# A change to a kernel

A Trainium2 kernel in Tile. Each change is traced through the code before it is run; then its result is given, and at the end why.

## The inputs

From the reference program:

~~~python
D_MODEL = 2048
BATCH = 1
SEQ = 512
DEPTH = 1
CHUNK = 64
N_META = 16
HEAD_DIM = 128
D_ATTN = D_MODEL // 2
ATTN_HEADS = D_ATTN // HEAD_DIM
POOL_WINDOWS = (2, 4, 8, 16)
N_POOL_GROUPS = len(POOL_WINDOWS)
D_POOL = D_MODEL // 2
POOL_GROUP_DIM = D_POOL // N_POOL_GROUPS
D_FF = 11 * D_MODEL // 4
CONV_WIDTH = 3
Q_BLOCK = 128
EPS = 1e-6
SPLIT_SIZES = (D_ATTN, D_ATTN, D_ATTN, ATTN_HEADS, D_POOL, D_MODEL, D_MODEL)
SPLIT_IDX = tuple(int(i) for i in np.cumsum(SPLIT_SIZES)[:-1])
D_IN = sum(SPLIT_SIZES)
F_OFF = 3 * D_ATTN
kernel_name = 'hybrid_fox_pool_convffn'
_drawn_inputs = setup_inputs
def setup_inputs(seed: int = 0) -> dict:
    key = jax.random.key(seed)
    ks = jax.random.split(key, 18)
    f32 = jnp.float32
    nrm = lambda k, shape, s: jax.random.normal(k, shape, f32) * s
    gain = lambda k, n: jnp.ones((DEPTH, n), f32) + nrm(k, (DEPTH, n), 0.02)
    b_in = nrm(ks[4], (DEPTH, D_IN), 0.02)
    f_bias = jax.random.uniform(ks[5], (DEPTH, ATTN_HEADS), f32, 1.0, 5.0)
    b_in = b_in.at[:, F_OFF:F_OFF + ATTN_HEADS].add(f_bias)
    return {
        'x': nrm(ks[0], (BATCH, SEQ, D_MODEL), 1.0),
        'meta_tokens': nrm(ks[1], (N_META, D_MODEL), 1.0),
        'mix_pre_g': gain(ks[2], D_MODEL),
        'w_in': nrm(ks[3], (DEPTH, D_MODEL, D_IN), D_MODEL ** -0.5),
        'b_in': b_in,
        'w_attn_o': nrm(ks[6], (DEPTH, D_ATTN, D_MODEL), D_ATTN ** -0.5),
        'pool_w': nrm(ks[7], (DEPTH, N_POOL_GROUPS, POOL_GROUP_DIM, POOL_GROUP_DIM), POOL_GROUP_DIM ** -0.5),
        'pool_scale': jnp.ones((DEPTH, D_POOL), f32) + nrm(ks[8], (DEPTH, D_POOL), 0.1),
        'w_pool_o': nrm(ks[9], (DEPTH, D_POOL, D_MODEL), D_POOL ** -0.5),
        'w_out': nrm(ks[10], (DEPTH, D_MODEL, D_MODEL), D_MODEL ** -0.5),
        'mix_post_g': gain(ks[11], D_MODEL),
        'ffn_pre_g': gain(ks[12], D_MODEL),
        'w_ffn_up': nrm(ks[13], (DEPTH, D_MODEL, 2 * D_FF), D_MODEL ** -0.5),
        'ffn_conv_w': nrm(ks[14], (DEPTH, CONV_WIDTH, 2 * D_FF), CONV_WIDTH ** -0.5),
        'ffn_conv_b': nrm(ks[15], (DEPTH, 2 * D_FF), 0.02),
        'w_ffn_down': nrm(ks[16], (DEPTH, D_FF, D_MODEL), D_FF ** -0.5),
        'ffn_post_g': gain(ks[17], D_MODEL),
    }
def setup_inputs(seed=0):
    import zlib
    import numpy as np
    out = dict(_drawn_inputs(seed))
    spreads = {}
    factors = {'mix_pre_g': 2.981,
     'mix_post_g': 3.519,
     'ffn_pre_g': 3.493,
     'ffn_conv_b': 3.475,
     'ffn_post_g': 4.884}
    for name, (base, spread) in spreads.items():
        noise = np.random.default_rng([zlib.crc32(name.encode()), seed]).standard_normal(out[name].shape)
        drawn = base * np.exp(spread * noise) if base else spread * noise
        out[name] = __import__('jax').numpy.asarray(drawn.astype(out[name].dtype))
    for name, factor in factors.items():
        out[name] = (out[name] * factor).astype(out[name].dtype)
    return out
~~~

## The kernel

This version passes the check below.

~~~python
from contextlib import ExitStack
import concourse.bass as bass
import concourse.tile as tile
from concourse import mybir
from concourse._compat import with_exitstack
F32 = mybir.dt.float32
F32R = mybir.dt.float32r
AF = mybir.ActivationFunctionType
OP = mybir.AluOpType
AX = mybir.AxisListType
PSUM = bass.MemoryType.PSUM
DRAM = bass.MemoryType.DRAM
RAW, HI, LO = 5, 4, 4
P = 128
D = 2048
KT = D // P
META = 16
SEQ = 512
L = META + SEQ
T0 = META - 2
NT = L - T0
NA = 258
NB = 256
HB = T0 + NA
H = 8
DFF = 5632
FT = DFF // P
GRP = 4
NG = FT // GRP
EPS = 1e-6
NEG = -1e30
SCALE = P ** -0.5
C_BIN = 0
C_G = [64, 80, 96, 112]
C_W = 128
C_B = C_W + 3 * 88
C_PS = C_B + 88
C_BF = C_PS + 8
C_N = C_BF + 1
def f32(ap):
    return ap.bitcast(F32)
@with_exitstack
def block(ctx, tc, xT, win, wf, wao, wpw, wpo, wout, wup, wdn, consts, out):
    nc = tc.nc
    ctx.enter_context(tc.manual_schedule())
    act, dve, pool, pe = nc.scalar, nc.vector, nc.gpsimd, nc.tensor
    cp = ctx.enter_context(tc.tile_pool(name="const", bufs=1))
    fp = ctx.enter_context(tc.tile_pool(name="act", bufs=70))
    wp = ctx.enter_context(tc.tile_pool(name="wts", bufs=2))
    sp = ctx.enter_context(tc.tile_pool(name="small", bufs=4))
    pp = ctx.enter_context(tc.tile_pool(name="psum", bufs=2, space=PSUM))
    dp = ctx.enter_context(tc.tile_pool(name="dram", bufs=1, space=DRAM))
    def F(name, dt=F32, n=L):
        return fp.tile([P, n], dt, name=name, tag="F")
    def mm_ps(name):
        return pp.tile([P, 1024], F32, name=name, tag="mm", bufs=3)
    def s_ps(name):
        return pp.tile([P, 512], F32, name=name, tag="s", bufs=2)
    cs = cp.tile([P, C_N], F32, name="cs")
    def col(i, n=1):
        return cs[:, i:i + n]
    order = []
    for h in range(H):
        order += [("in", h), ("in", 8 + h), ("in", 16 + h)]
    LAG = 4
    for i in range(16 + LAG):
        if i < 16:
            order.append(("in", 32 + i))
        if i >= LAG and (i - LAG) % 2 == 0:
            order.append(("ao", (i - LAG) // 2))
    order += [("in", 24 + j) for j in range(8)]
    LAG2 = 2
    for i in range(16 + LAG2):
        if i < 16:
            order.append(("in", 48 + i))
        if i == 0:
            order.append(("pw",))
        if i >= LAG2 and (i - LAG2) % 2 == 0:
            order.append(("po", (i - LAG2) // 2))
    order += [("out", i) for i in range(16)] * 2
    NH = 5
    ups = lambda f0, f1: [("up", s * FT + f) for f in range(f0, f1) for s in (0, 1)]
    order += ups(0, NH) * 2
    for g in range(NG):
        if g + 1 < NG:
            order += ups(max(NH, (g + 1) * GRP), (g + 2) * GRP)
        order += [("dn", g, m) for m in range(4)]
    srcs = {
        "in": lambda m: win[m], "ao": lambda c: wao[c], "pw": lambda: wpw, "po": lambda c: wpo[c],
        "out": lambda m: wout[m], "up": lambda m: wup[m], "dn": lambda g, m: wdn[g, m],
    }
    raws, ready = [], []
    at = {"load": 0, "conv": 0, "use": 0}
    NL = 2 * len(order)
    def load_next():
        n = at["load"]
        if n < NL:
            key = order[n // 2]
            raw = wp.tile([P, 1024], F32, name="wraw", tag="wraw", bufs=RAW)
            c = 1024 * (n % 2)
            nc.sync.dma_start(raw, srcs[key[0]](*key[1:])[:, c:c + 1024])
            raws.append(raw)
            at["load"] += 1
    def convert_next(copy=act.copy):
        n = at["conv"]
        if n < NL - 8:
            if n == at["load"]:
                load_next()
            raw = raws[n]
            raws[n] = None
            hi = wp.tile([P, 1024], F32R, name="whi", tag="whi", bufs=HI)
            lo = wp.tile([P, 1024], F32R, name="wlo", tag="wlo", bufs=LO)
            copy(hi, raw)
            dve.tensor_tensor(lo, raw, f32(hi), op=OP.subtract)
            ready.append((hi, lo))
            at["conv"] += 1
    def weights(*key, ahead=1):
        n = at["use"]
        assert order[n] == key, (order[n], key)
        at["use"] += 1
        while at["conv"] < min(NL - 8, 2 * n + 2 + (2 if ahead else -1)):
            convert_next()
        while at["load"] < min(NL, 2 * n + 2 + 2 * ahead + RAW):
            load_next()
        def w(t):
            if t >= 8 and ahead:
                while at["conv"] < min(NL - 8, 2 * n + 5):
                    convert_next()
            c = P * (t % 8)
            hi, lo = ready[2 * n + t // 8]
            return hi[:, c:c + P], lo[:, c:c + P]
        return w
    def last_weights(i):
        at["quarter"] = at.get("quarter", 2 * NL - 2 * 4 * 2)
        while at["quarter"] < min(2 * NL, 2 * NL - 16 + i + 5):
            q = at["quarter"]
            raw = raws[q // 2][:, 512 * (q % 2):512 * (q % 2 + 1)]
            hi, lo = F("dh", F32R, 512), F("dl", F32R, 512)
            split(raw, hi, lo)
            last_w.append((hi, lo))
            at["quarter"] += 1
            while at["load"] < min(NL, q // 2 + 1 + RAW):
                load_next()
        return last_w[i]
    last_w = []
    class Side:
        def __init__(self):
            self.gens, self.wait = [], 0.0
        def add(self, gen):
            self.gens.append(gen)
        def tick(self, us):
            if self.gens:
                self.wait -= us
            while self.gens and self.wait <= 0:
                try:
                    self.wait += next(self.gens[0])
                except StopIteration:
                    self.gens.pop(0)
        def finish(self):
            while self.gens:
                self.wait = 0.0
                self.tick(0.0)
    side = Side()
    def split(src, hi, lo):
        act.copy(hi, src)
        dve.tensor_tensor(lo, src, f32(hi), op=OP.subtract)
    def mm3(parts, nk, w, x):
        us = sum(3 * (xs.stop - xs.start) / 2330.0 for _, xs in parts)
        for k in range(nk):
            wh, wl = w(k)
            xh, xl = x(k)
            for j, (a, b) in enumerate(((wh, xh), (wh, xl), (wl, xh))):
                for po, xs in parts:
                    pe.matmul(po, a, b[:, xs], start=k == 0 and j == 0, stop=k == nk - 1 and j == 2)
            side.tick(us)
    ones = cp.tile([P, P], F32, name="ones")
    pool.memset(ones, 1.0)
    ident = cp.tile([P, P], F32, name="ident")
    pool.affine_select(ident, ones, [[1, P]], OP.is_equal, 0.0, base=0, channel_multiplier=-1)
    def rstd_from(accs, dst, n, ps=None):
        if ps is None:
            ps, c0 = s_ps("ps_rs"), 0
            parts = [(slice(0, n), slice(0, n))]
        else:
            c0, parts = 248, FULL
        for po, c in parts:
            for j, t in enumerate(accs):
                pe.matmul(ps[:, po], ones, t[:, c], start=j == 0, stop=j == len(accs) - 1)
        a, s = F("rs_a", n=n), F("rs_s", n=n)
        dve.tensor_scalar(a, ps[:, c0:c0 + n], 1.0 / D, EPS, op0=OP.mult, op1=OP.add)
        act.activation(s, a, AF.Sqrt)
        dve.reciprocal(dst, s)
        dve.tensor_tensor(s, a, dst, op=OP.mult)
        dve.scalar_tensor_tensor(s, s, -0.5, dst, op0=OP.mult, op1=OP.mult)
        dve.scalar_tensor_tensor(dst, s, 1.5, dst, op0=OP.add, op1=OP.mult)
    FULL = [(slice(248, 512), slice(0, 264)), (slice(512, 776), slice(264, 528))]
    TAIL = [(slice(254, 512), slice(T0, HB)), (slice(512, 768), slice(HB, L))]
    wfr = cp.tile([P, KT * H + KT], F32, name="wfr")
    xr = [F("xr") for _ in range(KT)]
    nc.sync.dma_start(wfr, wf)
    for k in range(KT):
        nc.sync.dma_start(xr[k], xT[k])
        if k in (1, 7, 13, 15):
            load_next()
        if k == 2:
            nc.sync.dma_start(cs, consts)
    warm = sp.tile([P, 1], F32, name="warm", bufs=1)
    dve.memset(warm, 0.0)
    act.activation(warm, warm, AF.Identity)
    wf_s2 = [wp.tile([P, 8, P], F32R, name="wf_s", tag="wlo", bufs=LO) for _ in range(2)]
    wfr3 = wfr[:, :KT * H].rearrange("p (k m) -> p k m", m=H)
    dve.memset(f32(wf_s2[0]), 0.0)
    pool.memset(f32(wf_s2[1]), 0.0)
    def split_f(t):
        src = wfr3[:, 8 * t:8 * t + 8]
        act.copy(wf_s2[t][:, :, 0:H], src)
        dve.tensor_tensor(wf_s2[t][:, :, 32:32 + H], src, f32(wf_s2[t][:, :, 0:H]), op=OP.subtract)
    xh = [F("xh", F32R) for _ in range(KT)]
    xl = [F("xl", F32R) for _ in range(KT)]
    xacc = [F("acc"), F("acc")]
    sq = {}
    def square_sum(k):
        if k >= 2:
            (pool if k % 2 else dve).tensor_tensor(xacc[k % 2], xacc[k % 2], sq.pop(k), op=OP.add)
    pf, pq = [s_ps("pf"), s_ps("pf")], mm_ps("pq")
    w_f = lambda k: wf_s2[k // 8][:, k % 8]
    w_q = None
    for k in range(KT):
        g = wfr[:, KT * H + k:KT * H + k + 1]
        if k == 0:
            split_f(0)
        act.activation(xh[k], xr[k], AF.Identity, scale=g)
        dve.scalar_tensor_tensor(xl[k], xr[k], g, f32(xh[k]), op0=OP.mult, op1=OP.subtract)
        if k == 1:
            w_q = weights("in", 0, ahead=0)
            split_f(1)
        if k < 2:
            act.activation(xacc[k], xr[k], AF.Square)
        else:
            sq[k] = F("sq")
            if k % 2:
                pool.tensor_tensor(sq[k], xr[k], xr[k], op=OP.mult)
            else:
                act.activation(sq[k], xr[k], AF.Square)
        if k >= 3:
            square_sum(k - 3)
        for j, b in enumerate((xh, xl)):
            for po, xs in zip(pf, (slice(0, 264), slice(264, L))):
                pe.matmul(po[:, :264], w_f(k), b[k][:, xs], start=k == 0 and j == 0, stop=k == KT - 1 and j == 1)
        for kk in ((), (0, 1))[k == 1] if k < 2 else (k,):
            for j, (a, b) in enumerate(((0, xh), (0, xl), (1, xh))):
                for po, xs in TAIL:
                    pe.matmul(pq[:, po], w_q(kk)[a], b[kk][:, xs], start=kk == 0 and j == 0,
                              stop=kk == KT - 1 and j == 2)
        if k == 7:
            convert_next()
    for k in range(KT - 3, KT):
        square_sum(k)
    pq = pq[:, 254:768]
    rstd = cp.tile([P, L], F32, name="rstd")
    c_dram = dp.tile([H, L], F32, name="c_dram")
    ccol = cp.tile([P, 4, H], F32, name="ccol")
    ccol2 = cp.tile([2, H], F32, name="ccol2")
    cmeta = cp.tile([2, H, META], F32, name="cmeta")
    def norm_x():
        yield 7.0
        rstd_from(xacc, rstd, L, mm_ps("ps_rs"))
    def forget():
        fx, fa, fb, fc = (F(n)[:H] for n in ("fx", "fa", "fb", "fc"))
        for e in range(2):
            c = slice(264 * e, 264 * e + 264)
            act.copy(fa[:, c], pf[e][32:32 + H, :264])
            dve.tensor_tensor(fx[:, c], fa[:, c], pf[e][:H, :264], op=OP.add)
        dve.tensor_tensor(fx, fx, rstd[:H], op=OP.mult)
        act.activation(fx, fx, AF.Identity, bias=cs[:H, C_BF:C_BF + 1])
        act.activation(fa, fx, AF.Abs)
        yield 2.0
        act.activation(fa, fa, AF.Exp, scale=-1.0)
        dve.tensor_scalar(fb, fa, 1.0, None, op0=OP.add)
        act.activation(fc, fb, AF.Ln)
        yield 2.0
        dve.tensor_scalar(fb, fb, -1.0, None, op0=OP.add)
        dve.tensor_tensor(fa, fa, fb, op=OP.subtract)
        dve.tensor_tensor(fc, fc, fa, op=OP.add)
        dve.scalar_tensor_tensor(fx, fx, 0.0, fc, op0=OP.min, op1=OP.subtract)
        yield 2.0
        cur, nxt = fx, fa
        sh = 1
        while sh < L:
            dve.tensor_copy(nxt[:, :sh], cur[:, :sh])
            dve.tensor_tensor(nxt[:, sh:], cur[:, sh:], cur[:, :L - sh], op=OP.add)
            cur, nxt = nxt, (fb if nxt is fa else fa)
            sh *= 2
            yield 2.0
        nc.gpsimd.dma_start(c_dram, cur)
        nc.gpsimd.dma_start(cmeta, c_dram[:, :META].unsqueeze(0).to_broadcast([2, H, META]))
        yield 12.0
        pc = s_ps("pc")
        for i in range(4):
            pe.transpose(pc[:, 8 * i:8 * i + 8], cur[:, META + P * i:META + P * (i + 1)], ident[:H, :H])
        dve.tensor_copy(ccol, pc[:, :32].rearrange("p (i h) -> p i h", h=H))
        pc2 = s_ps("pc2")
        pe.transpose(pc2[:2, :H], cur[:, T0:META], ident[:H, :H])
        dve.tensor_copy(ccol2, pc2[:2, :H])
    def proj(name, w, full):
        ps = mm_ps(name)
        parts = FULL if full else TAIL
        mm3([(ps[:, po], xs) for po, xs in parts], KT, w, lambda k: (xh[k], xl[k]))
        return ps[:, 248:776] if full else ps[:, 254:768]
    vmeta = cp.tile([P, H, META], F32, name="vmeta")
    ah, al = [None] * H, [None] * H
    s2 = cp.tile([2, H, META], F32, name="s2")
    def qkv(h):
        r = {}
        def evac(nm, base, full, ps):
            cols = slice(0, L) if full else slice(T0, L)
            b = col(C_BIN + base + h)
            t = F("t_" + nm)
            dve.tensor_tensor(t[:, cols], ps, rstd[:, cols], op=OP.mult)
            if nm == "v":
                act.activation(t, t, AF.Identity, bias=b)
                r["v"] = t
                dve.tensor_copy(vmeta[:, h, :], t[:, :META])
            else:
                hi, lo = F(nm + "h", F32R), F(nm + "l", F32R)
                act.activation(hi[:, cols], t[:, cols], AF.Identity, bias=b)
                dve.scalar_tensor_tensor(lo[:, cols], t[:, cols], b, f32(hi[:, cols]), op0=OP.add, op1=OP.subtract)
                r[nm] = (hi, lo)
        todo = []
        for nm, base, full in (("q", 0, False), ("k", 8, True), ("v", 16, True)):
            if h == 0 and nm == "q":
                todo.append((nm, base, full, pq))
                continue
            todo.append((nm, base, full, proj("p" + nm, weights("in", base + h), full)))
            if h == 0 and nm == "k":
                side.finish()
                side.add(forget())
            for e in todo:
                evac(*e)
            todo = []
        return r
    def crow_load(h):
        crow = F("crow")
        nc.gpsimd.dma_start(crow, c_dram[h:h + 1, :].to_broadcast([P, L]))
        return crow
    def normalise(s, st, nk):
        dve.reciprocal(st[:, 3:4], st[:, 2:3])
        dve.tensor_scalar(s[:, :nk], s[:, :nk], st[:, 3:4], None, op0=OP.mult)
    def attention(h, r):
        crow = crow_load(h)
        yield 3.0
        qh, ql = r["q"]
        kh, kl = r["k"]
        vT = r["v"]
        vh, vl = F("vh", F32R, SEQ), F("vl", F32R, SEQ)
        vmh = sp.tile([META, P], F32R, name="vmh", bufs=2)
        vml = sp.tile([META, P], F32R, name="vml", bufs=2)
        pv = s_ps("pv")
        for j in range(4):
            pe.transpose(pv[:, P * j:P * (j + 1)], vT[:, META + P * j:META + P * (j + 1)], ident)
        split(pv, vh, vl)
        pvm = s_ps("pvm")
        pe.transpose(pvm[:META, :P], vT[:, :META], ident)
        split(pvm[:META, :P], vmh, vml)
        yield 2.0
        p2 = s_ps("p2")
        for j, (a, b) in enumerate(((qh, kh), (qh, kl), (ql, kh))):
            pe.matmul(p2[:, :256], a[:, T0:T0 + P], b[:, :256], start=j == 0, stop=j == 2)
        dve.tensor_copy(s2[:, h, :], p2[:2, :META])
        yield 1.5
        probs = [None] * 4
        for i in (3, 2, 1, 0):
            q0 = META + P * i
            nk = q0 + P
            dd = F("dd")
            act.activation(dd[:, :nk], crow[:, :nk], AF.Identity, scale=-1.0, bias=ccol[:, i, h:h + 1])
            pool.affine_select(dd[:, q0:nk], dd[:, q0:nk], [[-1, P]], OP.is_ge, NEG, base=0, channel_multiplier=1)
            if i < 3:
                ps = s_ps("ps")
                parts = [(ps[:, :max(nk, 256)], slice(0, max(nk, 256)))]
                pss = ps[:, :nk]
            else:
                ps = mm_ps("ps3")
                parts = [(ps[:, po], xs) for po, xs in FULL]
                pss = ps[:, 248:776]
            for j, (a, b) in enumerate(((qh, kh), (qh, kl), (ql, kh))):
                for po, xs in parts:
                    pe.matmul(po, a[:, q0:nk], b[:, xs], start=j == 0, stop=j == 2)
            s = F("s")
            dve.scalar_tensor_tensor(s[:, :nk], pss, SCALE, dd[:, :nk], op0=OP.mult, op1=OP.add)
            st = sp.tile([P, 4], F32, name="st", bufs=6)
            dve.reduce_max(st[:, 0:1], s[:, :nk], axis=AX.X)
            dve.tensor_scalar(st[:, 1:2], st[:, 0:1], -1.0, None, op0=OP.mult)
            act.activation(s[:, :nk], s[:, :nk], AF.Exp, bias=st[:, 1:2], accum_out=st[:, 2:3])
            probs[i] = (s, st, nk)
            yield 2.6
            if i < 3:
                normalise(*probs[i + 1])
        normalise(*probs[0])
        yield 2.5
        pth, ptl = [None] * 4, [None] * 4
        for j in (3, 2, 1, 0):
            pt = (s_ps if j % 2 else mm_ps)("pt")
            for i in range(j, 4):
                pe.transpose(pt[:, P * i:P * (i + 1)], probs[i][0][:, META + P * j:META + P * (j + 1)], ident)
            hi, lo = F("pth", F32R, SEQ), F("ptl", F32R, SEQ)
            if j == 3:
                pool.memset(f32(hi[:, 256:384]), 0.0)
                pool.memset(f32(lo[:, 256:384]), 0.0)
            split(pt[:, P * j:512], hi[:, P * j:], lo[:, P * j:])
            pth[j], ptl[j] = hi, lo
            yield 1.4
        pm = s_ps("pm")
        for i in range(4):
            pe.transpose(pm[:META, P * i:P * (i + 1)], probs[i][0][:, :META], ident)
        mh, ml = F("pth", F32R, SEQ), F("ptl", F32R, SEQ)
        split(pm[:META], mh[:META], ml[:META])
        yield 3.0
        pa = s_ps("pa")
        steps = [(vmh, vml, mh[:META], ml[:META], 0)]
        for j in range(4):
            c = slice(P * j, P * (j + 1))
            steps.append((vh[:, c], vl[:, c], pth[j], ptl[j], min(P * j, 256)))
        for n, (a, b, c, d, q0) in enumerate(steps):
            for j, (u, w) in enumerate(((a, c), (a, d), (b, c))):
                pe.matmul(pa[:, q0:], u, w[:, q0:], start=n == 0 and j == 0, stop=n == 4 and j == 2)
        ah[h], al[h] = F("ah", F32R), F("al", F32R)
        split(pa, ah[h][:, META:], al[h][:, META:])
        yield 0
    def meta_queries():
        d2 = cp.tile([2, H, META], F32, name="d2")
        dve.tensor_tensor(d2, ccol2.unsqueeze(2).to_broadcast([2, H, META]), cmeta, op=OP.subtract)
        dve.scalar_tensor_tensor(s2, s2, SCALE, d2, op0=OP.mult, op1=OP.add)
        pool.affine_select(s2, s2, [[0, H], [-1, META]], OP.is_ge, NEG, base=T0, channel_multiplier=1)
        m2 = cp.tile([2, H], F32, name="m2")
        z2 = cp.tile([2, H], F32, name="z2")
        dve.reduce_max(m2, s2, axis=AX.X)
        dve.tensor_tensor(s2, s2, m2.unsqueeze(2).to_broadcast([2, H, META]), op=OP.subtract)
        act.activation(s2, s2, AF.Exp)
        dve.reduce_sum(z2, s2, axis=AX.X)
        dve.reciprocal(z2, z2)
        dve.tensor_tensor(s2, s2, z2.unsqueeze(2).to_broadcast([2, H, META]), op=OP.mult)
        mask = cp.tile([P, H, 2], F32, name="mask")
        m1 = cp.tile([P, H, 2], F32, name="m1")
        on = ones[:, :16].rearrange("p (h q) -> p h q", q=2)
        pool.affine_select(m1, on, [[-META, H], [0, 2]], OP.is_ge, 0.0, base=0, channel_multiplier=1)
        pool.affine_select(mask, m1, [[META, H], [0, 2]], OP.is_ge, 0.0, base=META - 1, channel_multiplier=-1)
        yield 4.0
        pt = s_ps("pt2")
        pe.transpose(pt[:, :2], s2.rearrange("q h k -> q (h k)"), ident[:2, :2])
        bd = cp.tile([P, H, 2], F32, name="bd")
        dve.tensor_tensor(bd, pt[:, :2].unsqueeze(1).to_broadcast([P, H, 2]), mask, op=OP.mult)
        vm = cp.tile([P, P], F32, name="vm")
        pvm = s_ps("pvm2")
        pe.transpose(pvm[:, :P], vmeta.rearrange("p h k -> p (h k)"), ident)
        dve.tensor_copy(vm, pvm[:, :P])
        yield 4.0
        pa = s_ps("pa2")
        pe.matmul(pa[:, :16], vm, bd.rearrange("p h q -> p (h q)"), start=True, stop=True)
        for h in range(H):
            split(pa[:, 2 * h:2 * h + 2], ah[h][:, T0:META], al[h][:, T0:META])
        yield 0
    def last_attention(h, r):
        yield from attention(h, r)
        yield from meta_queries()
    side.add(norm_x())
    for h in range(H):
        r = qkv(h)
        side.add(attention(h, r) if h < H - 1 else last_attention(h, r))
    def gate(name, m):
        return gate_act(proj(name, weights("in", m), False), m)
    def gate_act(ps, m):
        t = F("gt")
        dve.tensor_tensor(t[:, T0:], ps, rstd[:, T0:], op=OP.mult)
        act.activation(t[:, T0:], t[:, T0:], AF.Sigmoid, bias=col(C_BIN + m))
        return t
    def half_proj(name, w, i, xs_h, xs_l):
        ps = mm_ps(name)
        mm3([(ps[:, po], xs) for po, xs in TAIL], 8, lambda k: w(8 * (i % 2) + k), lambda k: (xs_h[k], xs_l[k]))
        return ps[:, 254:768]
    mp, sig = [], {}
    for i in range(16 + LAG):
        if i < 16:
            sig[i] = gate("pga", 32 + i)
        if i >= LAG:
            j = i - LAG
            if j == 0:
                side.finish()
            if j % 2 == 0:
                w = weights("ao", j // 2)
            ps = half_proj("pao", w, j, ah, al)
            m = sig.pop(j)
            dve.tensor_tensor(m[:, T0:], m[:, T0:], ps, op=OP.mult)
            mp.append(m)
    yh, yl = [], []
    dh, dl = {}, {}
    def pool_out(g, w):
        for a in range(2):
            ps = mm_ps("py")
            mm3([(ps[:, po], xs) for po, xs in TAIL], 2, lambda k: w(4 * g + 2 * a + k),
                lambda k: (dh[2 * g + k], dl[2 * g + k]))
            s = col(C_PS + 2 * g + a)
            hi, lo = F("yh", F32R), F("yl", F32R)
            act.activation(hi[:, T0:], ps[:, 254:768], AF.Identity, scale=s)
            dve.scalar_tensor_tensor(lo[:, T0:], ps[:, 254:768], s, f32(hi[:, T0:]), op0=OP.mult, op1=OP.subtract)
            yh.append(hi)
            yl.append(lo)
    for j in range(8):
        ps = proj("pu", weights("in", 24 + j), True)
        u, d = F("u"), F("d")
        win_ = 2 << (j // 2)
        dve.tensor_tensor(u, ps, rstd, op=OP.mult)
        act.activation(u, u, AF.Identity, bias=col(C_BIN + 24 + j))
        a, sh, v = u, 1, 0
        while sh < win_:
            b = F("us")
            if win_ < 16:
                v += sh
                dve.tensor_tensor(b[:, v:], a[:, v:], a[:, v - sh:L - sh], op=OP.add)
            else:
                dve.tensor_copy(b[:, :sh], a[:, :sh])
                dve.tensor_tensor(b[:, sh:], a[:, sh:], a[:, :L - sh], op=OP.add)
            a, sh = b, sh * 2
        dve.scalar_tensor_tensor(d[:, T0:], a[:, T0:], 1.0 / win_, u[:, T0:], op0=OP.mult, op1=OP.subtract)
        if win_ == 16:
            dve.scalar_tensor_tensor(d[:, T0:T0 + 1], a[:, T0:T0 + 1], 1.0 / (T0 + 1), u[:, T0:T0 + 1],
                                     op0=OP.mult, op1=OP.subtract)
        dh[j], dl[j] = F("dh", F32R), F("dl", F32R)
        split(d[:, T0:], dh[j][:, T0:], dl[j][:, T0:])
    HALF = [(0, NA, T0), (NA, NB, HB)]
    mh, ml = [None] * KT, [None] * KT
    def split_m(e, ks):
        o, n, c = HALF[e]
        for k in ks:
            if e == 0:
                mh[k], ml[k] = F("mh", F32R), F("ml", F32R)
            split(mp[k][:, c:c + n], mh[k][:, c:c + n], ml[k][:, c:c + n])
    for i in range(16 + LAG2):
        if i < 16:
            ps = proj("pgp", weights("in", 48 + i), False)
            if i == 0:
                w = weights("pw")
                for g in range(4):
                    pool_out(g, w)
            sig[i] = gate_act(ps, 48 + i)
        if i >= LAG2:
            j = i - LAG2
            if j % 2 == 0:
                w = weights("po", j // 2)
            ps = half_proj("ppo", w, j, yh, yl)
            t = sig.pop(j)
            dve.tensor_tensor(t[:, T0:], t[:, T0:], ps, op=OP.mult)
            dve.tensor_tensor(mp[j][:, T0:], mp[j][:, T0:], t[:, T0:], op=OP.add)
        if i >= 16:
            split_m(0, range(14) if i == 16 else (14, 15))
    def split_m_later():
        for k in range(KT):
            yield 1.0
            split_m(1, [k])
    side.add(split_m_later())
    r_dram = dp.tile([KT, P, SEQ], F32, name="r_dram")
    hb = [[], []]
    rs2 = rstd[:, T0:]
    def mixer_out(e):
        o, n, c = HALF[e]
        mix = []
        acc = F("acc2")
        for i in range(KT):
            w = weights("out", i)
            ps = s_ps("pw")
            mm3([(ps[:, :n], slice(c, c + n))], KT, w, lambda k: (mh[k], ml[k]))
            t = F("mix", n=NA)
            act.copy(t[:, :n], ps[:, :n])
            mix.append(t)
            if i == 0:
                act.activation(acc[:, :n], ps[:, :n], AF.Square)
            else:
                sq = F("sq2", n=NA)
                act.activation(sq[:, :n], ps[:, :n], AF.Square)
                dve.tensor_tensor(acc[:, :n], acc[:, :n], sq[:, :n], op=OP.add)
        return mix, acc
    def mixer_norm(e, mix, acc, pace):
        o, n, c = HALF[e]
        yield 4.0
        rs1, acc2 = F("rs1", n=NA), F("acc3", n=NA)
        xs = [None] * (KT + 3)
        def x_load(i):
            if i < KT:
                xs[i] = F("x2", n=NA)
                nc.sync.dma_start(xs[i][:, :n], xT[i][:, c:c + n])
        for i in range(3):
            x_load(i)
        rstd_from([acc], rs1[:, :n], n)
        rows = []
        for i in range(KT + 2):
            yield pace
            if i < KT:
                t = mix[i]
                dve.scalar_tensor_tensor(t[:, :n], t[:, :n], col(C_G[1] + i), rs1[:, :n], op0=OP.mult, op1=OP.mult)
            if i >= 2:
                p, hl, g, sq = rows[i - 2]
                dve.scalar_tensor_tensor(hl[:, NA:NA + n], p[:, :n], g, f32(hl[:, :n]), op0=OP.mult, op1=OP.subtract)
                if i > 2:
                    pool.tensor_tensor(acc2[:, :n], acc2[:, :n], sq[:, :n], op=OP.add)
                rows[i - 2] = None
            if i < KT:
                pool.tensor_tensor(t[:, :n], t[:, :n], xs[i][:, :n], op=OP.add)
                xs[i] = None
                x_load(i + 3)
                rows.append((t, F("h2", F32R, 516), col(C_G[2] + i), F("sq3", n=NA) if i else acc2))
                s = max(c, META)
                nc.sync.dma_start(r_dram[i][:, s - META:c + n - META], t[:, s - c:n])
            if 1 <= i <= KT:
                p, hl, g, sq = rows[i - 1]
                act.activation(hl[:, :n], p[:, :n], AF.Identity, scale=g)
                act.activation(sq[:, :n], p[:, :n], AF.Square)
                hb[e].append(hl)
        yield 3.0
        rstd_from([acc2], rs2[:, o:o + n], n)
    st = mixer_out(0)
    side.finish()
    side.add(mixer_norm(0, *st, 4.3))
    st = mixer_out(1)
    side.finish()
    side.add(mixer_norm(1, *st, 2.1))
    yacc = [None] * KT
    def combine(zg, zv, f, acts):
        v, g = F("cv", n=SEQ), F("cv", n=SEQ)
        ms = ((zg, g, f), (zv, v, FT + f))
        for z, a, m in ms:
            act.activation(a, z[:, 2:NT], AF.Identity, scale=col(C_W + 2 * 88 + m), bias=col(C_B + m))
        yield 1.5
        for z, a, m in ms:
            dve.scalar_tensor_tensor(a, z[:, 1:NT - 1], col(C_W + 88 + m), a, op0=OP.mult, op1=OP.add)
        for z, a, m in ms:
            dve.scalar_tensor_tensor(a, z[:, 0:SEQ], col(C_W + m), a, op0=OP.mult, op1=OP.add)
        act.activation(g, g, AF.Gelu_apprx_tanh)
        yield 2.0
        dve.tensor_tensor(g, g, v, op=OP.mult)
        yield 0.7
        hi, lo = F("fh", F32R, SEQ), F("fl", F32R, SEQ)
        split(g, hi, lo)
        acts.append((hi, lo))
        yield 0.1
    def up_half(e, m, z):
        o, n, c = HALF[e]
        w = weights("up", m)
        ps = s_ps("pu0")
        mm3([(ps[:, :n], slice(0, n))], KT, w,
            lambda k: (hb[e][k][:, :n], hb[e][k][:, NA:NA + n]))
        dve.tensor_tensor(z[:, o:o + n], ps[:, :n], rs2[:, o:o + n], op=OP.mult)
    def up_full(m):
        w = weights("up", m)
        ps = mm_ps("pup")
        for k in range(KT):
            wh, wl = w(k)
            for j in range(3):
                a = (wh, wh, wl)[j]
                b = (0, NA, 0)[j]
                for e, (o, n, c) in enumerate(HALF):
                    pe.matmul(ps[:, 254 + o:254 + o + n], a, hb[e][k][:, b:b + n],
                              start=k == 0 and j == 0, stop=k == KT - 1 and j == 2)
            side.tick(3 * NT / 2330.0)
        z = F("z")
        dve.tensor_tensor(z[:, :NT], ps[:, 254:768], rs2, op=OP.mult)
        return z
    acts = [[] for _ in range(NG)]
    def up_group(g):
        for f in range(max(NH, g * GRP), (g + 1) * GRP):
            zg, zv = up_full(f), up_full(FT + f)
            side.add(combine(zg, zv, f, acts[g]))
    zs = {}
    for e in range(2):
        if e == 1:
            side.finish()
        for f in range(NH):
            for m in (f, FT + f):
                if e == 0:
                    zs[m] = F("z")
                up_half(e, m, zs[m])
            if e == 1:
                side.add(combine(zs.pop(f), zs.pop(FT + f), f, acts[f // GRP]))
    def down(g, m4, xs, c0, n, sink):
        w = weights("dn", g, m4)
        for a in range(4):
            ps = s_ps("pd") if a % 2 else mm_ps("pdm")
            mm3([(ps[:, :n], slice(c0, c0 + n))], GRP, lambda k: w(4 * a + k), lambda k: xs[k])
            sink(4 * m4 + a, ps[:, :n])
    def accumulate(i, ps):
        if yacc[i] is None:
            yacc[i] = F("yacc", n=SEQ)
            act.copy(yacc[i], ps)
        else:
            dve.tensor_tensor(yacc[i], yacc[i], ps, op=OP.add)
    for g in range(NG - 1):
        up_group(g + 1)
        assert len(acts[g]) == GRP
        for m4 in range(4):
            down(g, m4, acts[g], 0, SEQ, accumulate)
        acts[g] = None
    side.finish()
    def final(c0, accs, rr):
        yield 4.0
        rs3 = F("rs3", n=256)
        rstd_from(accs, rs3, 256)
        ys = [yacc[i][:, c0:c0 + 256] for i in range(KT)]
        def scale(eng, i):
            if c0:
                eng.tensor_tensor(ys[i], ys[i], rs3, op=OP.mult)
            else:
                dve.scalar_tensor_tensor(ys[i], ys[i], col(C_G[3] + i), rs3, op0=OP.mult, op1=OP.mult)
        def add_out(eng, i):
            eng.tensor_tensor(ys[i], ys[i], rr[i // 2][:, 256 * (i % 2):256 * (i % 2) + 256], op=OP.add)
            nc.sync.dma_start(out[i][:, c0:c0 + 256], ys[i])
        for i in range(0, KT - 1, 3):
            for f in (scale, add_out):
                for j, eng in enumerate((dve, dve, pool) if c0 else (dve, pool, pool)):
                    f(eng, i + j)
            yield 2.2
        for f in (scale, add_out):
            f(dve, KT - 1)
    act.activation(warm, warm, AF.Sqrt)
    wl_ = [None] * KT
    for e in range(2):
        c0 = 256 * e
        acc = F("acc4", n=256)
        accs, todo = [acc], []
        def square(i, y):
            sq = F("sq4", n=256) if i else acc
            act.activation(sq, y, AF.Square)
            if e:
                act.activation(y, y, AF.Identity, scale=col(C_G[3] + i))
            if i >= KT - 3:
                accs.append(sq)
            elif i:
                (dve if i % 2 else pool).tensor_tensor(acc, acc, sq, op=OP.add)
        for i in range(KT):
            if e == 0:
                wl_[i] = last_weights(i)
            wh, wl = wl_[i]
            ps = s_ps("pd") if i % 2 else mm_ps("pdm")
            mm3([(ps[:, :256], slice(c0, c0 + 256))], GRP,
                lambda k: (wh[:, P * k:P * (k + 1)], wl[:, P * k:P * (k + 1)]), lambda k: acts[NG - 1][k])
            y = yacc[i][:, c0:c0 + 256]
            dve.tensor_tensor(y, y, ps[:, :256], op=OP.add)
            todo.append((i, y))
            if i >= 2:
                square(*todo.pop(0))
        for t in todo:
            square(*t)
        rr = []
        for i in range(0, KT, 2):
            rr.append(F("rr", n=SEQ))
            nc.sync.dma_start(rr[-1].rearrange("p (a n) -> p a n", a=2),
                              r_dram[i:i + 2, :, c0:c0 + 256].rearrange("a p n -> p a n"))
        side.add(final(c0, accs, rr))
    side.finish()
_ORDER = ["xT", "win", "wf", "wao", "wpw", "wpo", "wout", "wup", "wdn", "consts"]
def _arrange(inputs):
    import numpy as np
    a = {k: np.asarray(v) for k, v in inputs.items()}
    r = np.concatenate([a["meta_tokens"], a["x"][0]], axis=0)
    w_in, b_in = a["w_in"][0], a["b_in"][0]
    cols = np.r_[0:3072, 3080:8200]
    def stationary(w):
        k, m = w.shape
        return w.reshape(k // P, P, m // P, P).transpose(2, 1, 0, 3)
    def pairs(w):
        s = stationary(w)
        return s.reshape(s.shape[0] // 2, 2, P, s.shape[2], P).transpose(0, 2, 1, 3, 4)
    def vec(v):
        return v.reshape(-1, P).T
    wd = a["w_ffn_down"][0].reshape(NG, GRP, P, 4, 4, P).transpose(0, 3, 2, 4, 1, 5)
    bf = np.zeros((P, 1), b_in.dtype)
    bf[:H, 0] = b_in[3072:3080]
    consts = np.concatenate(
        [vec(b_in[cols])] + [vec(a[n]) for n in ("mix_pre_g", "mix_post_g", "ffn_pre_g", "ffn_post_g")]
        + [vec(a["ffn_conv_w"][0][j]) for j in range(3)] + [vec(a["ffn_conv_b"][0]), vec(a["pool_scale"][0]), bf],
        axis=1)
    pw = np.stack([stationary(a["pool_w"][0][g]).transpose(1, 0, 2, 3) for g in range(4)])
    res = {
        "xT": r.T.reshape(KT, P, L),
        "win": stationary(w_in[:, cols]).reshape(64, P, 2048),
        "wf": np.concatenate([w_in[:, 3072:3080].reshape(KT, P, H).transpose(1, 0, 2).reshape(P, KT * H),
                              vec(a["mix_pre_g"][0])], axis=1),
        "wao": pairs(a["w_attn_o"][0]).reshape(8, P, 2048),
        "wpw": pw.transpose(1, 0, 2, 3, 4).reshape(P, 2048),
        "wpo": pairs(a["w_pool_o"][0]).reshape(8, P, 2048),
        "wout": stationary(a["w_out"][0]).reshape(KT, P, 2048),
        "wup": stationary(a["w_ffn_up"][0]).reshape(2 * FT, P, 2048),
        "wdn": wd.reshape(NG, 4, P, 2048),
        "consts": consts,
    }
    return {k: np.ascontiguousarray(v) for k, v in res.items()}
def kernel(**inputs):
    import numpy as np
    import concourse.bacc as bacc
    from concourse.bass_utils import run_bass_kernel_spmd
    arrays = _arrange(inputs)
    nc = bacc.Bacc("TRN2", target_bir_lowering=False, num_devices=1)
    args = [nc.dram_tensor(n, arrays[n].shape, F32, kind="ExternalInput").ap() for n in _ORDER]
    out = nc.dram_tensor("out", (KT, P, SEQ), F32, kind="ExternalOutput").ap()
    with tile.TileContext(nc) as tc:
        block(tc, *args, out)
    r = run_bass_kernel_spmd(nc, [arrays], core_ids=[0])
    got = r.results[0]["out"]
    return np.ascontiguousarray(got.transpose(2, 0, 1).reshape(1, SEQ, D))
~~~

## The check

Each version is built for the chip and then run in the instruction-level simulator with its race detector on. The run must end, and the outputs must be finite and agree with the reference within bounds. A version can fail by a data race, a semaphore race, a deadlock, NaN or inf, wrong values, a read of memory that it has not written, or a refusal by the build. The simulator fills memory that was never written with NaN and refuses most reads of bytes that still belong to an earlier tile. Tile gives a tile its slot at its first write; tiles of one tag take their slots in the order in which the code first writes them, while other ready work may be reordered; a deadlock over slots is found when the kernel is built. The race detector takes semaphore waits and drains, with what follows from them, as order. Queue order serves between TensorE's matmuls and transposes, except in the row-tile case below; on another engine it does not order a compute instruction's write after an earlier compute instruction's read, whatever the distance. It also counts as data races, when nothing orders them, two engines on one PSUM bank and 32-partition quadrant, reads included; two matmuls from different row tiles of one tiling mode into one bank and quadrant; and two Pool instructions in which different Q7 cores both read or both write the same 16 partitions, the cores being counted from each operand's start partition. A wait on an engine's compute instruction covers its earlier compute instructions. Most reads of SBUF or PSUM bytes last written under another tensor's name are refused, padding included.

## Change 1, to the kernel above

~~~diff
--- before.py
+++ after.py
@@ -11,6 +11,7 @@
 PSUM = bass.MemoryType.PSUM
 DRAM = bass.MemoryType.DRAM
 RAW, HI, LO = 5, 4, 4
+NOUT, P0 = 8, 2.2
 P = 128
 D = 2048
 KT = D // P
@@ -77,7 +78,9 @@
             order.append(("pw",))
         if i >= LAG2 and (i - LAG2) % 2 == 0:
             order.append(("po", (i - LAG2) // 2))
-    order += [("out", i) for i in range(16)] * 2
+    out_steps = [(i, (0,)) for i in (0, 1)] + [(i, (0, 1)) for i in range(2, NOUT)]
+    out_steps += [(i, (0,)) for i in range(NOUT, KT)] + [(i, (1,)) for i in (0, 1, *range(NOUT, KT))]
+    order += [("out", i) for i, _ in out_steps]
     NH = 5
     ups = lambda f0, f1: [("up", s * FT + f) for f in range(f0, f1) for s in (0, 1)]
     order += ups(0, NH) * 2
@@ -561,24 +564,25 @@
     r_dram = dp.tile([KT, P, SEQ], F32, name="r_dram")
     hb = [[], []]
     rs2 = rstd[:, T0:]
-    def mixer_out(e):
-        o, n, c = HALF[e]
-        mix = []
-        acc = F("acc2")
-        for i in range(KT):
-            w = weights("out", i)
-            ps = s_ps("pw")
-            mm3([(ps[:, :n], slice(c, c + n))], KT, w, lambda k: (mh[k], ml[k]))
-            t = F("mix", n=NA)
-            act.copy(t[:, :n], ps[:, :n])
-            mix.append(t)
-            if i == 0:
-                act.activation(acc[:, :n], ps[:, :n], AF.Square)
-            else:
-                sq = F("sq2", n=NA)
-                act.activation(sq[:, :n], ps[:, :n], AF.Square)
-                dve.tensor_tensor(acc[:, :n], acc[:, :n], sq[:, :n], op=OP.add)
-        return mix, acc
+    mix = [[None] * KT for _ in range(2)]
+    macc = [F("acc2"), F("acc2")]
+    def mixer_out(i, es):
+        w = weights("out", i)
+        if len(es) == 2:
+            big = mm_ps("pw2")
+            pss = [big[:, 254:512], big[:, 512:768]]
+        else:
+            pss = [s_ps("pw")[:, :HALF[es[0]][1]]]
+        mm3([(ps, slice(HALF[e][2], HALF[e][2] + HALF[e][1])) for e, ps in zip(es, pss)], KT, w,
+            lambda k: (mh[k], ml[k]))
+        for e, ps in zip(es, pss):
+            n = HALF[e][1]
+            t = mix[e][i] = F("mix", n=NA)
+            act.copy(t[:, :n], ps)
+            sq = F("sq2", n=NA) if i else macc[e]
+            act.activation(sq[:, :n], ps, AF.Square)
+            if i:
+                dve.tensor_tensor(macc[e][:, :n], macc[e][:, :n], sq[:, :n], op=OP.add)
     def mixer_norm(e, mix, acc, pace):
         o, n, c = HALF[e]
         yield 4.0
@@ -617,12 +621,13 @@
                 hb[e].append(hl)
         yield 3.0
         rstd_from([acc2], rs2[:, o:o + n], n)
-    st = mixer_out(0)
+    for n, (i, es) in enumerate(out_steps):
+        mixer_out(i, es)
+        if n == KT - 1:
+            side.finish()
+            side.add(mixer_norm(0, mix[0], macc[0], P0))
     side.finish()
-    side.add(mixer_norm(0, *st, 4.3))
-    st = mixer_out(1)
-    side.finish()
-    side.add(mixer_norm(1, *st, 2.1))
+    side.add(mixer_norm(1, mix[1], macc[1], 2.1))
     yacc = [None] * KT
     def combine(zg, zv, f, acts):
         v, g = F("cv", n=SEQ), F("cv", n=SEQ)
~~~

### Trace

1. The diff, hunk by hunk.
- `NOUT, P0 = 8, 2.2`: two constants.
- `out_steps`: replaces the 32 "out" weight entries of `order` by a mixed list.
- `mixer_out(i, es)`: works on one i at a time, for one or both halves. It touches PSUM tags "mm" (`pw2`) and "s" (`pw`), F-tag tiles `mix`, `sq2` and `macc`, and the `mh`/`ml` columns of both halves.
- Driver loop: `mixer_norm(0, ...)` is added after n == 15 with pace 2.2, and `mixer_norm(1, ...)` after the whole list.

2. The step list. `[(0,(0,)), (1,(0,))]`, then i = 2..7 with (0,1), then i = 8..15 with (0,). That is 2 + 6 + 8 = 16 steps, n = 0..15. Then come i = 0, 1, 8..15 with (1,), which is 10 more, n = 16..25. Half 0 gets all 16 values of i by n = 15. Half 1 gets 2..7, then 0, 1, 8..15, also 16 values. `order` is built from the same list, so `assert order[n] == key` holds. `NL` falls by 12, and `NL - 8` still marks the last four "dn" entries. The weight stream closes.

3. Do the two-half steps read columns of `mh` that are not yet written? The second half is written by `split_m(1, [k])` inside `split_m_later`, a side generator that yields 1.0 before each k. The side's wait is at most 0 at the start, since the last generator has ended.
- Steps n = 0 and 1 tick 3*258/2330 = 0.332 for each k, 32 times, so 10.6 in all. Split k is traced once the elapsed time reaches k + 1, so k = 0..9 are traced by then.
- Step n = 2 ticks 3*514/2330 = 0.662 for each k. Before k = 10 the time is 10.6 + 6.6 = 17.2, above the 11 needed. Before k = 15 it is 20.5, above 16.
Every write is traced ahead of its read, so Tile draws the dependency. This closes.

4. PSUM of the pair step. `big[:, 254:512]` ends at the bank border and holds 258 columns; `big[:, 512:768]` holds 256 columns in the next bank. Each is at most one bank, which is what the Trainium skill's PSUM page asks of a matmul output. Each part has its own `start` at k == 0, j == 0, and each group has a bank to itself, so the clearing of written bits over one bank does not touch the other group. The evacuation is by ScalarE alone, after the groups have stopped. Tags: 3 x 4 KiB + 2 x 2 KiB = 16 KiB, unchanged. This closes.

5. Slots of tag F, 70 in all. Can a new tile wait for one that only later code releases?
- At n = 2: `mh`/`ml` 32, `mp` at most 16, `mix` 4, accumulators and `sq2` 3. The total is 55.
- In `mixer_norm(0)` at iteration i, at the first write of `h2`: `mh`/`ml` 32, remaining `mix[0]` 17 - i, `h2` i, `xs` 3, `sq3` 1, `rs1` and `acc3` 2, `macc[1]` 1. The total is 56 plus the `mix[1]` tiles.
- A half-1 step lasts 16*3*256/2330 = 5.27. At i = 12 the time is 4 + 13*2.2 = 32.6, so 6 of those steps are complete and `mix[1]` holds 12 tiles: 68. From i = 13 the `xs` tiles run out, and at i = 15 the sum is 53 + 13 = 66.
- At the end: 32 + 16 `h2` + 16 `mix[1]` and a few more, below 70.
No slot deadlock appears. `side.finish()` after the loop leaves `mixer_norm(1)` in the same place as before.

6. The accumulators, half 0. `sq = F("sq2", n=NA) if i else macc[e]` sends the square of i = 0 straight into `macc[0]` at n = 0. For i = 1..15, `if i:` adds `sq` to it. The first access is a write, and the sum is complete at n = 15, when `mixer_norm(0, ...)` is added. Half 0 closes.

7. The accumulators, half 1. Is i = 0 the first there too? By step 2 the first half-1 step is n = 2 with i = 2. Its lines for e = 1 run as follows:
- `t = mix[1][2]`, then `act.copy(t[:, :n], ps)`;
- `sq = F("sq2", n=NA)`, because i is 2, and the Square goes into `sq`;
- `dve.tensor_tensor(macc[e][:, :n], macc[e][:, :n], sq[:, :n], op=OP.add)` with e = 1.
Who wrote `macc[1]` before? It comes from `macc = [F("acc2"), F("acc2")]`, which writes nothing. No memset touches it, and steps n = 0 and 1 carry only e = 0. So this add reads 256 columns of a tile with no earlier write.

8. What do those bytes hold? The tile gets its slot at its first write, which is this very add. The F tag has 70 slots, turned over many times by attention, gates and pooling, so the slot carries bytes last written under an earlier tile's name. The check refuses such a read. Were the slot fresh, the bytes would be unwritten NaN, which is still a read of memory never written.

9. The later effect, had the read been allowed. At n = 16, i = 0 with e = 1 makes `sq = macc[1]`, and the Square overwrites it. That discards the junk together with the squares of i = 2..7. The sum for half 1 would then cover 10 of 16 row blocks, `rs1` would be too large by about sqrt(16/10) = 1.26, and the values would be finite but wrong. That comes after the refused read and ranks below it.

10. The remaining places. `mixer_norm` receives `mix[0]` and `mix[1]` fully filled. `mix[e][:, :n]` writes 258 or 256 of `NA` columns, and the reads use the same n. The pace P0 moves only the trace position of dependencies that Tile tracks. The new add and its neighbours work on tracked tiles. No race shows.

11. Weighing. The read of `macc[1]` at n = 2 happens on every schedule and comes before the wrong sum of step 9. The slot count gives no build-time deadlock ahead of it. The forecast is a refused read of memory the kernel has not written under that name, with wrong values as the lesser alternative.

Verdict before the run: it reads memory that it has not written, or goes out of bounds (chance of passing: 2 in 100).

### Result

The version read memory that it had not written, or went out of bounds.

~~~text
RuntimeError: Attempt to read data for sbuf tensor acc2_11016 (id: 1016) accessed memory that's potentially conflicting with
  - u_7821 (line 55, id: 766)
  - gt_10607 (line 55, id: 963)
~~~

## Trying a fix

Step 7 found this fault. `acc2_11016` (id 1016) is `macc[1]`, read by the add of the i = 2 step before any write; `u_7821` (id 766) and `gt_10607` (id 963) are earlier F-tag tiles on its bytes. The first square of each half must write its accumulator.

~~~diff
--- before.py
+++ after.py
@@ -578,9 +578,10 @@
         for e, ps in zip(es, pss):
             n = HALF[e][1]
+            first = all(m is None for m in mix[e])
             t = mix[e][i] = F("mix", n=NA)
             act.copy(t[:, :n], ps)
-            sq = F("sq2", n=NA) if i else macc[e]
+            sq = macc[e] if first else F("sq2", n=NA)
             act.activation(sq[:, :n], ps, AF.Square)
-            if i:
+            if not first:
                 dve.tensor_tensor(macc[e][:, :n], macc[e][:, :n], sq[:, :n], op=OP.add)
     def mixer_norm(e, mix, acc, pace):
~~~

`first` holds at i = 0 for half 0 and at i = 2 for half 1, so each accumulator is written before any add. The later i = 0 step of half 1 now adds, and all 16 squares count. The main risk is the F tag: with 68 tiles after i = 12 of `mixer_norm(0)`, and about 69 when a half-1 step writes `mix` and `sq2`, the 70 slots should just hold. No other hidden fault shows. Chance of passing: 90 in 100.

The patched version passed the check.

The run confirms that the refused read is gone, that both halves' sums give values within bounds, and that the 70 slots of tag F hold; the patched version was not run on a chip. The patch cures the fault, and with it the lost squares of i = 2 to 7. It gives up neither the paired steps nor the pace of 2.2, and it adds no wait beyond the data's own. The code shows no other place to mend.

## Why change 1 failed

The rule comes from the check: most reads of bytes last written under another tensor's name are refused, this add's among them, so the first visit to an accumulator must write it without reading it, unless earlier code has already set it to a start value. Before the change each half ran its own loop from i = 0, so `if i == 0` wrote `acc` before any add.

A second rule follows from step 9: no later visit may start the sum again. Tying the start to the first visit of each half, whatever i is, meets both.

A chip would be harmed too (not run): by the code, half 1 would be normalised with 10 of 16 blocks.

The trace in hindsight. The forecast was right, by the true cause. Step 7 decided it, with the first half-1 visit at i = 2, and step 8 gave the stale slot. The second fault, in step 9, also recounts: i = 0, 1 and 8 to 15 are 10 blocks, and sqrt(1.6) is about 1.26; the patched version does not have it. The message names `acc2` without saying which of the two; step 6 rules out half 0. The failing run ended early, but the patched version keeps the step list, the slot demand and the pace, and its pass bears out step 5 on the slots and step 10 on races.

To carry over. When a change reorders or splits the visits of a loop that starts an accumulator at index 0, list for each accumulator which index arrives first, and check that this visit starts the sum by a plain write, or that the accumulator was set to zero before it, and that no later visit restarts it.
